# A change to a kernel

A Trainium2 kernel in raw Bass. Each change is traced through the code before it is run; then its result is given, and at the end why.

## The inputs

From the reference program:

~~~python
D_MODEL = 1024
BATCH = 1
SEQ = 512
DEPTH = 1
HEAD_DIM = 64
A_HEADS = D_MODEL // 128
B_HEADS = D_MODEL // 256
C_HEADS = D_MODEL // 256
A_DIM = A_HEADS * HEAD_DIM
B_DIM = B_HEADS * HEAD_DIM
C_DIM = C_HEADS * HEAD_DIM
D_MIX = A_DIM + B_DIM + C_DIM
IN_SPLITS = (A_DIM, A_DIM, A_DIM, A_HEADS, 2 * B_DIM, B_DIM, B_HEADS, B_HEADS, B_DIM, C_DIM, C_DIM, C_DIM, C_DIM)
IN_WIDTH = 3 * A_DIM + A_HEADS + 4 * B_DIM + 2 * B_HEADS + 4 * C_DIM
Q_BLOCK = 128
MLSTM_CHUNK = 64
HGRN_CHUNK = 16
MLSTM_CONV = 4
FFN_CONV = 3
D_FF = ((8 * D_MODEL // 3 + 255) // 256) * 256
EPS = 1e-6
ROPE_THETA = 10000.0
NORM_EPS = 1e-6
DIFF_HEADS = 4
DIFF_HEAD_DIM = 64
DIFF_V_DIM = 2 * DIFF_HEAD_DIM
DIFF_WIDTH = DIFF_HEADS * DIFF_V_DIM
DIFF_QK_COLS = DIFF_HEADS * 2 * DIFF_HEAD_DIM
MLA_HEADS = 4
MLA_NOPE = 128
MLA_ROPE = 64
MLA_V = 128
MLA_Q_RANK = 384
MLA_KV_RANK = 256
MLA_WIDTH = MLA_HEADS * MLA_V
IN_COLS = sum(SPLIT_SIZES)
_drawn_inputs = setup_inputs
def setup_inputs(seed=0):
    out = dict(first_inputs(seed))
    for name, value in second_inputs(seed + 1).items():
        if name != "x":
            out[name + "_2"] = value
    return out
def setup_inputs(seed=0):
    import zlib
    import numpy as np
    out = dict(_drawn_inputs(seed))
    spreads = {}
    factors = {'a_q_g': 5.184,
     'a_k_g': 5.099,
     'out_g': 4.174,
     'norm_ffn_g': 4.647,
     'ffn_conv_b': 4.396,
     'norm_in_2': 3.403,
     'diff_lambda_q1_2': 43.584,
     'diff_lambda_q2_2': 8.0,
     'diff_lambda_k2_2': 8.0,
     'diff_subln_2': 22.538,
     'mla_q_norm_2': 8.0,
     'mla_kv_norm_2': 8.0,
     'diff_lambda_k1_2': 8.0}
    for name, (base, spread) in spreads.items():
        noise = np.random.default_rng([zlib.crc32(name.encode()), seed]).standard_normal(out[name].shape)
        drawn = base * np.exp(spread * noise) if base else spread * noise
        out[name] = __import__('jax').numpy.asarray(drawn.astype(out[name].dtype))
    for name, factor in factors.items():
        out[name] = (out[name] * factor).astype(out[name].dtype)
    return out
~~~

## The kernel

This version passes the check below. Parts that the changes do not touch are left out, as marked.

~~~python
from contextlib import ExitStack
import numpy as np
import concourse.bass as bass
from concourse import mybir
F32 = mybir.dt.float32
F32R = mybir.dt.float32r
BF16 = mybir.dt.bfloat16
I32 = mybir.dt.int32
ACT = mybir.ActivationFunctionType
ALU = mybir.AluOpType
AX = mybir.AxisListType
P = 128
T = 512
NB = T // P
D = 1024
KD = D // P
HD = 64
AH, BH, CH = 8, 4, 4
LC = 16
NC = T // LC
DFF = 2816
FT = DFF // P
FHALF = (12, FT - 12)
# ... lines 24 to 29 left out
FIRST = 3
KIB = 1024
OFF_AQ, OFF_AK, OFF_AV, OFF_AF, OFF_BQK, OFF_BV, OFF_BI, OFF_BF, OFF_BO, OFF_CQ, OFF_CF, OFF_CI, OFF_CG, _ = (
    int(v) for v in np.cumsum([0, 512, 512, 512, 8, 512, 256, 4, 4, 256, 256, 256, 256, 256]))
OFF_DQ, OFF_DK, OFF_DV, OFF_DG, OFF_CQ2, OFF_CKV, OFF_KR, OFF_MG, OFF_GD, OFF_GM, _ = (
    int(v) for v in np.cumsum([0, 512, 512, 512, 512, 384, 256, 64, 512, 1024, 1024]))
# ... lines 36 to 46 left out
NCC = sum(n for _, n in CCOL.values())
# ... lines 48 to 51 left out
        at, n = CCOL[name]
# ... lines 53 to 70 left out
def two_blocks(nc, x_d, w_in_d, b_in_d, w_gate_d, w_out_d, w_up_d, w_down_d, pos_d, w_in2_d, lam_d, w_uq_d, w_ukv_d,
               w_pd_d, w_pm_d, w_out2_d, g_mix_d, g_fin_d, par_d, con_d, out_d):
    ctx = ExitStack()
    with ctx:
        base = 1152
        def sb(name, shape, dt, kib):
            return nc.alloc_sbuf_tensor_at(name, shape, dt, offset=base + int(round(kib * KIB)))
# ... lines 78 to 82 left out
        act_step, dve_step = (sem(n) for n in ("act_step", "dve_step"))
# ... lines 84 to 87 left out
        gate_ln, gate_m, gate_rows, gate_cols, gate_cols_out, negC_ready = (
            sem(n) for n in ("gate_ln", "gate_m", "gate_rows", "gate_cols", "gate_cols_out", "negC_ready"))
        hg_a, hg_a_used, hg_q, hg_att_s, hg_kdT_mm, hg_kdT_s = (
            sem(n) for n in ("hg_a", "hg_a_used", "hg_q", "hg_att_s", "hg_kdT_mm", "hg_kdT_s"))
        hg_vx, hg_u_mm, hg_u_s, hg_scan, hg_rep_mm, hg_dm, hg_in_mm, hg_o_mm, hg_n, hg_done = (
            sem(n) for n in ("hg_vx", "hg_u_mm", "hg_u_s", "hg_scan", "hg_rep_mm", "hg_dm", "hg_in_mm", "hg_o_mm", "hg_n", "hg_done"))
        nrm_sq, nrm_mm, nrm_rs, nrm_done, qk_done = (sem(n) for n in ("nrm_sq", "nrm_mm", "nrm_rs", "nrm_done", "qk_done"))
        conv_b, qkB_ready, ml_m_mm, ml_w, ml_e, ml_s_mm, ml_p, ml_o_mm, ml_o_s = (
# ... lines 96 to 99 left out
        ya_sq, ya_var, ya_rs, ya_n, ya_hi, ys_hi, y_lo = (sem(n) for n in ("ya_sq", "ya_var", "ya_rs", "ya_n", "ya_hi", "ys_hi", "y_lo"))
        n_sq, n_acc, n_mm, n_rs, col_mm, n_hi, n_lo = (sem(n) for n in ("n_sq", "n_acc", "n_mm", "n_rs", "col_mm", "n_hi", "n_lo"))
# ... lines 102 to 109 left out
        lat_sq, lat_rs, lat_t, lat_hi, lat_lo = (sem(n) for n in ("lat_sq", "lat_rs", "lat_t", "lat_hi", "lat_lo"))
# ... lines 111 to 124 left out
        con = sb("con", [P, NCC], F32, 96)
# ... lines 126 to 130 left out
        M = 104
        xtok = sb("xtok", [P, NB, D], F32, M + 28)
        htok = sb("htok", [P, NB, D], F32, M + 44)
# ... lines 134 to 142 stand in the diff
        qT = sb("qT", [P, 4, T], F32, M + 28)
        kT = sb("kT", [P, 4, T], F32, M + 36)
# ... lines 145 to 147 left out
        bv = sb("bv", [P, NB, BH, HD + 1], F32, M + 68.25)
        bo = sb("bo", [P, 2, T], F32, M + 72.5)
        cq = sb("cq", [P, 2, NC, LC + 1], F32, M + 76.5)
# ... lines 151 to 157 left out
        g2 = sb("g2", [96, T], F32, M + 104.75)
# ... lines 159 to 165 left out
        PM = [sb(f"PM{i}", [P, 1280], F32, M + 5 * i) for i in range(2)]
# ... lines 167 to 227 left out
        bank = [ctx.enter_context(nc.psum_tensor(f"bank{i}", [P, T], F32)) for i in range(6)]
        def cc(name, r=slice(0, P)):
            at, n = CCOL[name]
            return con[r, at:at + n]
# ... lines 232 to 245 left out
        colB = sm(32)
# ... lines 247 to 262 left out
        def chunk(name, *areas):
            parts, at = [], 0
# ... lines 265 to 274 left out
        tile_at = {}
        last_use = {}
        def tile(name, of=None):
            tile_at[name] = len(tiles)
            tiles.append(name)
            if of is not None:
                last_use[chunk_of[of]] = len(tiles) - 1
# ... lines 282 to 291 left out
        order = []
        def stage(*s):
            order.append(s)
# ... lines 295 to 302 left out
        def in_chunk(name, at):
            chunk(name, k_in[:, :, at:at + 256])
        for i in range(2):
# ... lines 306 to 315 stand in the diff
            for i in range(2):
                in_chunk(f"{kind}{i}", at + 256 * i)
        def in_tile(kind, i, of):
            if (kind, i) in tile_at:
                last_use[chunk_of[of]] = tile_at[kind, i]
# ... lines 321 to 417 stand in the diff
            chunk(f"wo_a{half}", k_out[:, 0:4, 512 * half:512 * half + 512])
        fox = [(qb, h) for qb in range(NB) for h in range(AH)]
        def attention(name, heads, norm, fill_at):
            n = NB * heads
            for u in range(n + 8):
# ... lines 423 to 441 left out
                for f in fill_at.get(u, []):
                    if f[0] in no_tile:
                        stage(*f)
                    elif len(f) == 3 and isinstance(f[2], int):
                        begin(*f)
                    elif len(f) == 3:
                        in_tile(*f)
# ... lines 449 to 464 stand in the diff
            stage("n_sq", 0, j)
            if j < KD // 2:
                stage("n_split", 0, j)
        stage("n_last", 0)
        for j in range(KD // 2, KD):
            stage("n_split", 0, j)
# ... lines 471 to 479 stand in the diff
            k0, nk = half * FHALF[0], FHALF[half]
            for j in range(KD):
                chunk(f"down{half}{j}", k_down[:, k0:k0 + nk, P * j:P * j + P])
# ... lines 483 to 499 left out
        for kind, at in (("dq", OFF_DQ), ("dk", OFF_DK), ("dv", OFF_DV)):
# ... lines 501 to 549 left out
        planned, order = order, []
        due = {last_use[c - FIRST]: c for c in range(FIRST, len(chunks))}
# ... lines 552 to 560 stand in the diff
        assert not due and not late
        landed = []
        for c, (name, parts, n) in enumerate(chunks):
            landed.append((landed[c - 2] if c >= 2 else 0) + 16 * sum(len(sources) for _, _, _, sources in parts))
# ... lines 565 to 575 left out
        def at_ring(name):
            return ring[tile_at[name] % 2]
        def v3(ap, b):
            return ap.rearrange("p (a b) -> p a b", b=b)
        def nslot(i, j):
            return (j + KD // 2) % KD if i == 0 else j
# ... lines 582 to 590 stand in the diff
        def _(sp):
            x_b = x_d.rearrange("(b p) d -> p b d", p=P)
            for b in range(NB):
                sp.dma_start(xtok[:, b, :], x_b[:, b, :]).then_inc(x_in[b], 16)
                if b == 0:
                    sp.dma_start(con[:, 0:P + 1], con_d[:, 0:P + 1]).then_inc(con_in, 16)
# ... lines 597 to 625 left out
        def _(pool):
# ... lines 627 to 637 left out
        def _(pe):
# ... lines 639 to 651 left out
            def open_bank(name):
                n = tile_at[name]
                if n >= 2:
                    pe.wait_ge(ring_free[n % 2], n // 2)
                return ring[n % 2]
            def channels(name, of, col, acts, nk=KD, part=0, before=None, turn=0, begun=0, until=None):
                out = at_ring(name) if begun else open_bank(name)
                wh, wl = weights(of, part)
                ah, al = acts
                pairs = [((wh[:, k, col:col + P], wl[:, k, col:col + P]), (ah[:, (k + turn) % KD, :], al[:, (k + turn) % KD, :]))
                         for k in range(begun, until or nk)]
                mm = product(out[:], pairs, before=before, first=(begun == 0), last=until is None)
                if until is None:
                    mm.then_inc(tile_done, 1)
            def tokens(name, of, i, acts, begun=0, until=2):
                out = at_ring(name) if begun else open_bank(name)
                wh, wl = weights(of)
                ah, al = acts
                for s in range(begun, until):
                    b = 2 * i + s
                    pairs = [((ah[:, k, b * P:b * P + P], al[:, k, b * P:b * P + P]), (wh[:, k, :], wl[:, k, :])) for k in range(KD)]
                    mm = product(out[:, 256 * s:256 * s + 256], pairs)
                if until == 2:
                    mm.then_inc(tile_done, 1)
# ... lines 676 to 681 left out
            for s in order:
# ... lines 683 to 696 left out
                elif kind in ("c_f", "c_q", "c_g", "b_o", "gates"):
                    def split(k):
# ... lines 699 to 721 stand in the diff
                    first = 0 if n == 0 else j
# ... lines 723 to 729 stand in the diff
                    pe.wait_ge(hg_q, 1)
# ... lines 731 to 733 left out
                elif kind == "hg_rep":
# ... lines 735 to 745 stand in the diff
                elif kind == "hg_u":
# ... lines 747 to 749 left out
                    pe.wait_ge(hg_vx, n + 1)
                    if n >= 2:
                        pe.wait_ge(hg_u_s, n - 1)
                    for hh in range(2):
                        mm = pe.matmul(bank[4 + n % 2][64 * hh:64 * hh + 64, :], kdT[:, p, b, 64 * hh:64 * hh + 64],
                                       Vx[2 * (n % 2) + hh][:], start=True, stop=True)
                    mm.then_inc(hg_u_mm, 1)
                elif kind == "hg_in":
                    p = s[1]
# ... lines 759 to 765 stand in the diff
                            mm = pe.matmul(bank[hh][r, b * P:b * P + P], ci[:, b, (2 * p + hh) * HD:(2 * p + hh + 1) * HD],
                                           Dm[hh][:, b, :], start=(b == 0), stop=False)
                    mm.then_inc(hg_in_mm, 1)
                elif kind == "hg_o":
                    p, b = s[1:]
                    pe.wait_ge(hg_scan, p + 1)
# ... lines 772 to 805 stand in the diff
                    h = s[1]
                    pe.wait_ge(ml_p, 4 * h + 4)
                    if h >= 1:
# ... lines 809 to 815 stand in the diff
                elif kind == "yb":
                    p = s[1]
                    out = open_bank(("yb", p))
# ... lines 819 to 852 left out
                elif kind == "fox_v":
# ... lines 854 to 858 left out
                    if qb % 2 == 0 and h % 4 == 0:
                        of = ("a_v", 2 * (h // 4) + qb // 2)
# ... lines 861 to 868 left out
                elif kind == "ya":
                    qb = s[1]
                    out = open_bank(("ya", qb))
                    pe.wait_ge(ya_n, qb + 1)
# ... lines 873 to 892 stand in the diff
                elif kind == "wo_b":
# ... lines 894 to 904 left out
                elif kind == "n_sum":
# ... lines 906 to 909 left out
                    pe.matmul(bank[0][:], cc("ones"), sacc[:], start=True, stop=True).then_inc(n_mm, 1)
                elif kind == "rs_col":
                    pe.wait_ge(n_rs, 2)
                    for b in range(NB):
                        mm = pe.matmul(bank[5][:, b:b + 1], rsn[:, b * P:b * P + P], con[:, 0:1], start=True, stop=True)
# ... lines 915 to 922 stand in the diff
                    def first(k):
                        pe.wait_ge(hid_lo, k0 + k + 1)
                    out = open_bank(s)
                    wh, wl = weights(f"down{half}{j}")
                    product(out[:], [((wh[:, k, :], wl[:, k, :]), (hidH[:, (k0 + k) % HSLOT, :], hidL[:, (k0 + k) % HSLOT, :]))
                                     for k in range(nk)], before=first if j == 0 else None).then_inc(tile_done, 1)
                elif kind in ("dq", "dk", "dg", "mg", "gd", "gm"):
                    def first(k):
                        pe.wait_ge(n_lo, KD + k + 1)
# ... lines 932 to 946 left out
                elif kind in ("qn", "qr", "kn"):
# ... lines 948 to 960 left out
                    first = 3 if kind == "kn" else 0
                    product(out[:], [(w, (latH[first + k][:], latL[first + k][:])) for k, w in enumerate(st)]).then_inc(tile_done, 1)
                elif kind == "mv":
# ... lines 964 to 966 left out
                    of = [w.rearrange("p k (h n) -> p k h n", h=4) for w in (wh, wl)]
# ... lines 968 to 1054 left out
                    def first(k):
                        pe.wait_ge(m_lo, k + 1)
# ... lines 1057 to 1066 left out
        def _(act):
# ... lines 1068 to 1073 left out
            def A(out, src, func, **more):
                home = {ACT.Exp: "natural_log_exp_and_others", ACT.Ln: "natural_log_exp_and_others", ACT.Silu: "silu_and_others",
                        ACT.Sin: "silu_and_others", ACT.Sigmoid: "sigmoid_and_others"}.get(func)
                if home is not None and home != loaded[0]:
                    loaded[0] = home
                    act.preload_act_table_set(home)
                return act.activation(out, src, func, **more)
            for s in order:
# ... lines 1082 to 1111 left out
                elif kind == "c_q":
                    p = s[1]
                    act.wait_ge(tile_done, upto(s))
                    A(cq[:, p, :, 0:LC], v3(at_ring(s)[:], LC), ACT.Silu, bias=pc("b_cq", p)).then_inc(bank_free(s), 1)
                elif kind == "c_g":
                    act.wait_ge(tile_done, upto(s))
                    A(cg[:, s[1], :], at_ring(s)[:], ACT.Silu, bias=pc("b_cg", s[1])).then_inc(bank_free(s), 1)
                elif kind == "b_o":
                    act.wait_ge(tile_done, upto(s))
                    A(bo[:, s[1], :], at_ring(s)[:], ACT.Sigmoid, bias=pc("b_bo", s[1])).then_inc(bank_free(s), 1)
# ... lines 1122 to 1128 stand in the diff
                    A(g1[:], g1[:], ACT.Exp, scale=-1.0).then_inc(act_step, 1)
                    act.wait_ge(act_step, step())
                    A(g1[:], g1[:], ACT.Ln, bias=1.0).then_inc(gate_ln, 1)
                elif kind == "gate_exp":
                    act.wait_ge(gate_m, 1)
                    A(g3[32:36, :], g3[32:36, :], ACT.Exp, scale=-1.0).then_inc(gate_rows, 1)
# ... lines 1135 to 1139 left out
                elif kind == "hg_att_out":
                    act.wait_ge(hg_a_used, LC)
                    act.wait_ge(hg_q, 1)
                    A(attS[:], bank[0][:], ACT.Identity).then_inc(hg_att_s, 1)
                elif kind == "hg_kdT":
                    p = s[1]
                    act.wait_ge(hg_kdT_mm, p + 1)
                    A(kdT[:, p].rearrange("p b d -> p (b d)"), bank[4 + p][:], ACT.Identity).then_inc(hg_kdT_s, 1)
                elif kind == "hg_u":
# ... lines 1149 to 1157 stand in the diff
                    if n >= 2:
                        act.wait_ge(nrm_done, n - 1)
                    if kind == "hg_sq":
                        act.wait_ge(hg_o_mm, i + 1)
                        for hh in range(2):
# ... lines 1163 to 1165 left out
                    else:
                        src = (qT if i < 4 else kT)[:, i % 4, :]
                        of = ("a_q" if i < 4 else "a_k", i % 4)
                        act.wait_ge(bank_free(of), drains(of))
                        A(scr[n % 2][:], src, ACT.Square).then_inc(nrm_sq, 1)
                elif kind in ("hg_y", "qk_norm"):
                    n = s[1] + (2 if kind == "qk_norm" else 0)
                    act.wait_ge(nrm_mm, n + 1)
                    A(scr[n % 2][:], nrm_bank(n)[:], ACT.Ln, bias=cc("eps"), scale=1.0 / HD).then_inc(act_step, 1)
                    act.wait_ge(act_step, step())
                    A(scr[n % 2][:], scr[n % 2][:], ACT.Exp, scale=-0.5).then_inc(nrm_rs, 1)
# ... lines 1177 to 1186 stand in the diff
                    act.wait_ge(act_step, step())
                    A(rsB, msB, ACT.Exp, scale=-0.5).then_inc(yb_rs, 1)
# ... lines 1189 to 1211 left out
                elif kind == "y_split":
                    i = s[1]
                    src = (bo if i < 2 else cg)[:, i % 2, :]
# ... lines 1215 to 1218 left out
                        act.wait_ge(tile_done, upto(("a_v", 3)))
# ... lines 1220 to 1224 left out
                elif kind == "n_sq":
                    i, j = s[1:]
                    src = ("wo_a", j) if i == 0 else ("down", 1, j)
                    act.wait_ge(bank_free(src), drains(src))
                    before = (KD - 1) * i + max(j - 2, 0)
# ... lines 1230 to 1391 left out
        def _(dve):
# ... lines 1393 to 1396 left out
            TT, TS, STT, CP = dve.tensor_tensor, dve.tensor_scalar, dve.scalar_tensor_tensor, dve.tensor_copy
# ... lines 1398 to 1402 left out
            for s in order:
# ... lines 1404 to 1498 left out
                elif kind == "decay":
# ... lines 1500 to 1503 left out
                    for part in range(3):
                        CP(negT[:], negC[:]).then_inc(dve_step, 1)
                        dve.wait_ge(dve_step, step())
                        CP(negB[32 * part:32 * part + 8, :], negT[:]).then_inc(negC_ready, 1)
                        dve.wait_ge(negC_ready, part + 1)
                        if part < 2:
                            TT(negC[:], negC[:], negT[:], ALU.subtract).then_inc(dve_step, 1)
# ... lines 1511 to 1528 stand in the diff
                    dve.wait_ge(hg_a, n + 1)
                    m = LC + 1 - j
                    ins = TT(q64[:, :, j:LC + 1], q64[:, :, j:LC + 1], f64[:, :, j:j + 1].broadcast_to([P, 64, m]), ALU.mult)
# ... lines 1532 to 1540 left out
                elif kind == "hg_rep":
                    p, hh = s[1:]
# ... lines 1543 to 1547 left out
                elif kind == "hg_vx":
# ... lines 1549 to 1552 left out
                    of = ("c_i", b // 2)
# ... lines 1554 to 1560 left out
                    ins.then_inc(hg_vx, 1)
                elif kind == "hg_scan":
                    p = s[1]
                    CP(Gx[:], cq[:, p, :, LC:LC + 1].rearrange("p c o -> p o c").broadcast_to([P, HD // 2, NC])).then_inc(dve_step, 1)
                    dve.wait_ge(dve_step, step())
# ... lines 1566 to 1572 stand in the diff
                            dve.wait_ge(dve_step, step())
                    ins.then_inc(hg_scan, 1)
                    dve.wait_ge(hg_scan, p + 1)
                elif kind == "hg_y":
                    p = s[1]
                    dve.wait_ge(nrm_rs, p + 1)
# ... lines 1579 to 1585 left out
                elif kind == "conv":
# ... lines 1587 to 1590 left out
                    dve.wait_ge(bank_free(("b_qk", t)), drains(("b_qk", t)))
                    TS(qkB[:, t, :], bqk[:, t, 0:T], pc("w_bconv", t), None, ALU.mult).then_inc(dve_step, 1)
                    dve.wait_ge(dve_step, step())
                    for k in range(1, 4):
                        ins = STT(qkB[:, t, :], bqk[:, t, k:k + T], pc("w_bconv", 4 * k + t), qkB[:, t, :], ALU.mult, ALU.add)
                        if k < 3:
# ... lines 1597 to 1620 stand in the diff
                    dve.wait_ge(ml_o_mm, h + 1)
                    CP(Oh[:].rearrange("p b e -> p (b e)"), bank[3][:, 0:260]).then_inc(ml_o_s, 1)
                    dve.wait_ge(ml_o_s, h + 1)
                    den = Oh[:, :, HD:HD + 1].rearrange("p b o -> p (b o)")
# ... lines 1625 to 1684 left out
                elif kind == "ya":
# ... lines 1686 to 1689 left out
                    TT(yt[:], v3(at_ring(s)[:], P), wide(pc("g_out", 0, 4), P), ALU.mult).then_inc(bank_free(s), 1)
                elif kind == "ya_l":
                    qb = s[1]
                    dve.wait_ge(ya_hi, qb + 1)
# ... lines 1694 to 1700 stand in the diff
                elif kind == "wo_a":
                    j = s[1]
                    dve.wait_ge(tile_done, upto(s))
                    dve.wait_ge(bank_free(("wo_b", j)), drains(("wo_b", j)))
                    TT(xT[:, j, :], xT[:, j, :], at_ring(s)[:], ALU.add).then_inc(bank_free(s), 1)
# ... lines 1706 to 1712 left out
                elif kind == "n_split":
                    i, j = s[1:]
                    src = ("wo_a", j) if i == 0 else ("down", 1, j)
# ... lines 1716 to 1978 left out
        at, n = PCOL[name]
# ... lines 1980 to 1983 left out
    for name, at, n in (("b_aq", OFF_AQ, 512), ("b_ak", OFF_AK, 512), ("b_bqk", OFF_BQK, 512), ("b_bo", OFF_BO, 256),
                        ("b_cq", OFF_CQ, 256), ("b_cf", OFF_CF, 256), ("b_cg", OFF_CG, 256)):
# ... lines 1986 to 1996 left out
    for row, at, n in ((0, OFF_AF, AH), (32, OFF_BI, BH), (64, OFF_BF, BH)):
# ... lines 1998 to 2015 left out
~~~

## The check

Each version is built for the chip and then run in the instruction-level simulator with its race detector on. The run must end, and the outputs must be finite and agree with the reference within bounds. A version can fail by a data race, a semaphore race, a deadlock, NaN or inf, wrong values, a read of memory that it has not written, or a refusal by the build. The simulator fills memory that was never written with NaN and refuses most reads of bytes that still belong to an earlier tile.

## Change 1, to the kernel above

~~~diff
--- before.py
+++ after.py
@@ -134,9 +134,9 @@
         zeros = sb("zeros", [P, T], BF16, M + 113.75)
         sqx = sb("sqx", [P, NB, D], F32, M + 12)
         gmix = sb("gmix", [P, D], F32, M)
-        U = sb("U", [P, HD, NC], F32, M)
+        U = [sb(f"U{i}", [P, HD, NC], F32, M + 44 * i) for i in range(2)]
         Gx = sb("Gx", [P, HD // 2, NC], F32, M + 8)
-        Ab = [sb(f"Ab{i}", [P, 2, T], F32, M + 12 + 4 * i) for i in range(2)]
+        Ab = [sb(f"Ab{i}", [P, 2, T], F32, M + (12, 16, 28, 32)[i]) for i in range(4)]
         Vx = [sb(f"Vx{i}", [P, 8, HD], F32, M + 12 + 2 * i) for i in range(4)]
         kd = sb("kd", [P, 2, NC, LC], F32, M + 20)
         kdT = sb("kdT", [P, 2, NB, P], F32, M + 24)
@@ -306,10 +306,10 @@
             chunk(f"c_f{i}", k_in[:, :, OFF_CF + P * i:OFF_CF + P * i + P])
         in_chunk("c_q", OFF_CQ)
         chunk("gates", w_gate_d)
+        in_chunk("c_i", OFF_CI)
         for i in range(2):
             in_chunk(f"b_qk{i}", OFF_BQK + 256 * i)
         in_chunk("c_g", OFF_CG)
-        in_chunk("c_i", OFF_CI)
         in_chunk("b_o", OFF_BO)
         in_chunk("b_v", OFF_BV)
         for kind, at in (("a_q", OFF_AQ), ("a_k", OFF_AK), ("a_v", OFF_AV)):
@@ -321,97 +321,121 @@
             else:
                 tile((kind, i), of)
             stage(kind, i)
-        def begin(kind, i, part):
-            if part == 0:
+        begun = {}
+        def begin(kind, i, until):
+            if (kind, i) not in begun:
                 tile((kind, i))
-            stage("begin", kind, i, part)
+            stage("begin", kind, i, begun.get((kind, i), 0), until)
+            begun[kind, i] = until
         att = iter(range(LC - 1, -1, -1))
+        def each(kind, *parts):
+            for p, b in parts:
+                stage(kind, p, b)
+        def first_half(kind, i, of):
+            begin(kind, i, 1 if kind in ("c_i", "b_v", "a_v") else KD // 2)
+        def two_halves(kind, i, of, between=(), after=()):
+            first_half(kind, i, of)
+            for s in between:
+                stage(*s)
+            in_tile(kind, i, of)
+            for s in after:
+                stage(*s)
+        def products(n):
+            for _ in range(n):
+                stage("hg_att", next(att))
         in_tile("c_f", 0, "c_f0")
         in_tile("c_f", 1, "c_f1")
         in_tile("c_q", 0, "c_q")
         in_tile("c_q", 1, "c_q")
         stage("hg_begin")
-        def attend(n):
-            for _ in range(n):
-                stage("hg_att", next(att))
+        products(2)
         in_tile("gates", 0, "gates")
-        attend(2)
-        in_tile("b_qk", 0, "b_qk0")
-        attend(3)
-        in_tile("b_qk", 1, "b_qk0")
-        attend(3)
-        in_tile("b_qk", 2, "b_qk1")
-        attend(3)
-        in_tile("b_qk", 3, "b_qk1")
-        attend(3)
-        in_tile("c_g", 0, "c_g")
-        attend(2)
-        in_tile("c_g", 1, "c_g")
+        products(1)
+        stage("gate_ln")
+        windows = iter(range(LC - 1, -1, -1))
+        for kind, i, of in (("c_i", 0, "c_i"), ("c_i", 1, "c_i"), ("b_qk", 0, "b_qk0"), ("b_qk", 1, "b_qk0"),
+                            ("b_qk", 2, "b_qk1"), ("b_qk", 3, "b_qk1"), ("c_g", 0, "c_g"), ("c_g", 1, "c_g")):
+            first_half(kind, i, of)
+            stage("hg_win", next(windows))
+            if (kind, i) < ("c_g", 0) or kind == "c_i" or (kind, i) == ("c_g", 0):
+                products(1)
+            in_tile(kind, i, of)
+            stage("hg_win", next(windows))
+            if kind != "c_g":
+                products(1)
+            if (kind, i) == ("b_qk", 3):
+                stage("conv", 0)
+            if (kind, i) == ("c_g", 0):
+                stage("conv", 1)
+        stage("hg_att_out")
+        first_half("b_o", 0, "b_o")
+        each("hg_kdT", (0, 0), (1, 0))
+        each("hg_vx", (0, 0), (0, 1))
+        in_tile("b_o", 0, "b_o")
+        stage("conv", 2)
+        first_half("b_o", 1, "b_o")
+        each("hg_u", (0, 0), (0, 1))
+        each("hg_vx", (0, 2), (0, 3))
+        each("hg_rep", (0, 0), (0, 1))
+        in_tile("b_o", 1, "b_o")
+        each("hg_u", (0, 2), (0, 3))
+        each("hg_vx", (1, 0), (1, 1))
+        stage("hg_scan", 0)
+        stage("conv", 3)
+        stage("conv_act")
+        first_half("b_v", 0, "b_v")
+        stage("hg_in", 0)
+        in_tile("b_v", 0, "b_v")
+        each("hg_o", (0, 0), (0, 1))
+        each("hg_u", (1, 0), (1, 1))
+        each("hg_vx", (1, 2), (1, 3))
+        first_half("b_v", 1, "b_v")
+        each("hg_o", (0, 2), (0, 3))
+        stage("hg_sq", 0)
+        in_tile("b_v", 1, "b_v")
+        each("hg_u", (1, 2), (1, 3))
+        stage("hg_scan", 1)
+        each("hg_rep", (1, 0), (1, 1))
+        first_half("a_q", 0, "a_q0")
+        stage("hg_y", 0)
+        in_tile("a_q", 0, "a_q0")
         stage("gate_math")
-        stage("hg_att_out")
-        stage("hg_kdT", 0)
-        stage("hg_kdT", 1)
-        in_tile("c_i", 0, "c_i")
+        first_half("a_q", 1, "a_q0")
+        stage("hg_in", 1)
+        each("hg_o", (1, 0))
         stage("gate_exp")
-        def each(kind, p, parts):
-            for i in parts:
-                stage(kind, p, i)
-        each("hg_vx", 0, (0, 1))
-        in_tile("c_i", 1, "c_i")
-        each("hg_u", 0, (0, 1))
-        each("hg_vx", 0, (2, 3))
-        in_tile("b_o", 0, "b_o")
+        in_tile("a_q", 1, "a_q0")
+        each("hg_o", (1, 1))
+        first_half("a_q", 2, "a_q1")
+        each("hg_o", (1, 2), (1, 3))
+        stage("hg_sq", 1)
+        in_tile("a_q", 2, "a_q1")
         stage("gate_cols")
-        each("hg_u", 0, (2, 3))
-        each("hg_rep", 0, (0, 1))
-        stage("hg_scan", 0)
-        stage("conv", 0)
-        in_tile("b_o", 1, "b_o")
-        each("hg_vx", 1, (0, 1))
-        stage("hg_in", 0)
-        each("hg_o", 0, (0, 1))
-        begin("b_v", 0, 0)
-        each("hg_o", 0, (2, 3))
-        stage("hg_sq", 0)
-        stage("conv", 1)
-        in_tile("b_v", 0, "b_v")
-        stage("hg_y", 0)
-        each("hg_u", 1, (0, 1))
-        each("hg_vx", 1, (2, 3))
-        stage("conv", 2)
-        in_tile("b_v", 1, "b_v")
-        each("hg_u", 1, (2, 3))
-        each("hg_rep", 1, (0, 1))
-        stage("hg_scan", 1)
-        stage("conv", 3)
-        stage("decay")
-        in_tile("a_q", 0, "a_q0")
-        stage("conv_act")
-        for part in range(3):
-            begin("a_q", 1, part)
-            if part == 0:
-                stage("hg_in", 1)
-            each("hg_o", 1, ((0,), (1,), (2, 3))[part])
-        stage("hg_sq", 1)
-        in_tile("a_q", 1, "a_q0")
         stage("hg_y", 1)
         stage("qk_sq", 0)
-        rest = [("a_q", 2, "a_q1"), ("a_q", 3, "a_q1")] + [("a_k", i, f"a_k{i // 2}") for i in range(4)]
-        rest += [("a_v", i, f"a_v{i // 2}") for i in (0, 2)]
-        for i, (kind, t, of) in enumerate(rest):
-            in_tile(kind, t, of)
+        def norm(i):
             stage("qk_norm", i)
             if i + 1 < 8:
                 stage("qk_sq", i + 1)
-            if 1 <= i <= BH:
-                stage("ml_o", i - 1)
-            if i < BH:
-                stage("ml", i)
-            if i == BH + 1:
-                stage("yb_norm")
-            if i >= BH + 2:
-                tile(("yb", i - BH - 2))
-                stage("yb", i - BH - 2)
+        for h, (kind, i, of) in enumerate([("a_q", 3, "a_q1")] + [("a_k", i, f"a_k{i // 2}") for i in range(4)]):
+            first_half(kind, i, of)
+            if h < BH:
+                stage("ml_m", h)
+            in_tile(kind, i, of)
+            if h >= 1:
+                stage("ml_o", h - 1)
+            if h < BH:
+                stage("ml_s", h)
+                norm(h)
+        stage("decay")
+        norm(4)
+        first_half("a_v", 0, "a_v0")
+        norm(5)
+        stage("yb_norm")
+        in_tile("a_v", 0, "a_v0")
+        norm(6)
+        first_half("a_v", 2, "a_v1")
+        norm(7)
         for half in range(2):
             chunk(f"wo_b{half}", k_out[:, 4:8, 512 * half:512 * half + 512])
         for half in range(2):
@@ -449,16 +473,17 @@
                     else:
                         tile(f)
                         stage(*f)
-        no_tile = ("y_split", "gate_act", "lat_t")
+        no_tile = ("y_split", "y_low", "gate_act", "lat_t")
         def wo_b(*js):
             return [("wo_b", j, f"wo_b{j // 4}") for j in js]
         attention("fox", AH, "ya", {
-            1: [("a_v", 1, 0)], 2: [("a_v", 1, "a_v0")], 3: [("a_v", 3, 0)], 4: [("a_v", 3, "a_v1"), ("y_split", 0)],
-            5: [("y_split", 1)], 6: [("wo_b", 0, 0), ("y_split", 2)], 7: [("y_split", 3)], 8: [("wo_b", 0, 1)], 9: wo_b(0),
-            10: [("wo_b", 1, 0)], 11: [("wo_b", 1, 1)], 13: wo_b(1), 14: [("wo_b", 2, 0)], 15: [("wo_b", 2, 1)], 16: wo_b(2),
-            17: [("wo_b", 3, 0)], 18: [("wo_b", 3, 1)], 19: wo_b(3), 22: [("wo_b", 4, 0)], 23: [("wo_b", 4, 1)], 24: wo_b(4),
-            34: [("wo_b", 5, 0), ("wo_b", 5, 1)], 36: wo_b(5) + [("wo_b", 6, 0), ("wo_b", 6, 1)], 37: wo_b(6),
-            38: [("wo_b", 7, 0), ("wo_b", 7, 1)] + wo_b(7)})
+            1: [("a_v", 2, "a_v1"), ("yb", 0), ("yb", 1), ("a_v", 1, 1)], 2: [("a_v", 1, "a_v0")], 3: [("a_v", 3, 1)],
+            4: [("y_split", 0), ("a_v", 3, "a_v1")], 5: [("y_low", 0), ("y_split", 1)], 6: [("y_low", 1), ("y_split", 2)],
+            7: [("y_low", 2), ("y_split", 3), ("wo_b", 0, 2)], 8: [("y_low", 3)], 9: [("wo_b", 0, 4)] + wo_b(0),
+            10: [("wo_b", 1, 2)], 11: [("wo_b", 1, 4)], 13: wo_b(1), 14: [("wo_b", 2, 2)], 15: [("wo_b", 2, 4)], 16: wo_b(2),
+            17: [("wo_b", 3, 2)], 18: [("wo_b", 3, 4)], 19: wo_b(3), 22: [("wo_b", 4, 2)], 23: [("wo_b", 4, 4)], 24: wo_b(4),
+            34: [("wo_b", 5, 2), ("wo_b", 5, 4)], 36: wo_b(5) + [("wo_b", 6, 2), ("wo_b", 6, 4)], 37: wo_b(6),
+            38: [("wo_b", 7, 2), ("wo_b", 7, 4)] + wo_b(7)})
         for j in range(KD):
             tile(("wo_a", j), f"wo_a{j // 4}")
             stage("wo_a", j)
@@ -471,9 +496,11 @@
         def up_pair(c):
             for kind, at in (("gate", 0), ("up", DFF)):
                 chunk(f"{kind}{c}", k_up[:, :, at + 256 * c:at + 256 * c + 256])
+                if (kind, c) == ("gate", 0):
+                    for i in range(2):
+                        begin(kind, i, KD // 2)
                 for i in (2 * c, 2 * c + 1):
-                    tile((kind, i), f"{kind}{c}")
-                    stage(kind, i)
+                    in_tile(kind, i, f"{kind}{c}")
                     if (kind, i) == ("gate", 0):
                         stage("n_sum", 0)
         def down_half(half):
@@ -552,9 +579,11 @@
         late = []
         for s in planned:
             order.append(s)
-            order += late
-            late = []
-            if s[0] != "begin" and s in tile_at and tile_at[s] in due:
+            drained = s[0] != "begin" and s in tile_at
+            if drained:
+                order += late
+                late = []
+            if drained and tile_at[s] in due:
                 c = due.pop(tile_at[s])
                 order.append(("w_hi", c))
                 late.append(("w_lo", c))
@@ -582,9 +611,10 @@
         def x_bank(b, half):
             return (ring + bank)[2 * b + half]
         def nrm_bank(n):
-            return bank[4 if n >= 1 else 2]
+            return bank[4]
+        SEG = (0, 512, 896, 1152)
         def score(b):
-            return (bank[1][:, 0:T], bank[2][:, 0:T - P], bank[5][:, 0:T - 2 * P], bank[2][:, T - P:T])[b]
+            return (bank[1][:, 0:T], bank[2][:, 0:T - P], bank[5][:, 0:T - 2 * P], bank[5][:, T - 2 * P:T - P])[b]
         HG = {("u", p, b): p * NB + b for p in range(2) for b in range(NB)}
         block = ctx.enter_context(nc.Block())
         @block.sync
@@ -699,23 +729,24 @@
                         if k % (KD // 2) == 0:
                             pe.wait_ge(h_lo, 2 * NB - 1 + k // (KD // 2))
                     if kind == "c_f":
-                        channels(s, f"c_f{s[1]}", 0, act, before=split if s[1] == 0 else None)
+                        channels(s, f"c_f{s[1]}", 0, act, before=split if s[1] == 0 else None, begun=begun.get(s, 0))
                     else:
-                        channels(s, kind, P * s[1], act)
+                        channels(s, kind, P * s[1], act, begun=begun.get(s, 0))
                 elif kind in ("b_qk", "a_q", "a_k"):
-                    channels((kind, s[1]), f"{kind}{s[1] // 2}", P * (s[1] % 2), act, begun=6 if s == ("a_q", 1) else 0)
+                    channels(s, f"{kind}{s[1] // 2}", P * (s[1] % 2), act, begun=begun.get(s, 0))
                 elif kind in ("c_i", "b_v"):
-                    tokens((kind, s[1]), kind, s[1], act, begun=1 if s == ("b_v", 0) else 0)
+                    tokens(s, kind, s[1], act, begun=begun.get(s, 0))
                 elif kind == "a_v":
-                    tokens((kind, s[1]), f"a_v{s[1] // 2}", s[1] % 2, act, begun=s[1] % 2)
+                    tokens(s, f"a_v{s[1] // 2}", s[1] % 2, act, begun=begun.get(s, 0))
                 elif kind == "gate_cols":
                     pe.wait_ge(gate_rows, 2)
+                    pe.wait_ge(hg_dm, 4)
                     for n, src in enumerate((g1, g3)):
                         for b in range(NB):
-                            mm = pe.transpose(bank[2][:, 16 * n + 4 * b:16 * n + 4 * b + 4], src[32:36, b * P:b * P + P],
+                            mm = pe.transpose(bank[3][:, 16 * n + 4 * b:16 * n + 4 * b + 4], src[32:36, b * P:b * P + P],
                                               con[32:36, 32:36])
                     mm.then_inc(gate_cols, 1)
-                elif kind == "hg_att":
+                elif kind == "hg_win":
                     j = s[1]
                     n = LC - 1 - j
                     pe.wait_ge(hg_a, n + 1)
@@ -723,7 +754,7 @@
                     row = CCOL["win"][0] + LC - 1 - j
                     for p in range(2):
                         mm = pe.matmul(v3(bank[0][64 * p:64 * p + 64, :], LC)[:, :, first:], con[:, row:row + 64],
-                                       v3(Ab[n % 2][:, p, :], LC)[:, :, first:], start=(n == 0), stop=(n == LC - 1))
+                                       v3(Ab[n % 4][:, p, :], LC)[:, :, first:], start=(n == 0), stop=(n == LC - 1))
                     mm.then_inc(hg_a_used, 1)
                 elif kind == "hg_kdT":
                     p = s[1]
@@ -735,11 +766,8 @@
                     p, hh = s[1:]
                     n = 2 * p + hh
                     pe.wait_ge(hg_att_s, 1)
-                    if n == 0:
-                        pe.wait_ge(gate_cols_out, 1)
                     if n >= 2:
                         pe.wait_ge(hg_dm, n - 1)
-                        pe.wait_ge(nrm_rs, 1)
                     at = slice(32 * n, 32 * n + LC)
                     pe.matmul(bank[2 + hh][:], cc("rep", at), attS[at, :],
                               start=True, stop=True).then_inc(hg_rep_mm, 1)
@@ -759,7 +787,6 @@
                     pe.wait_ge(hg_dm, 2 * p + 2)
                     if p == 1:
                         pe.wait_ge(hg_n, 2)
-                        pe.wait_ge(nrm_rs, 1)
                     for b in range(NB):
                         for hh in range(2):
                             r = slice(64 * hh, 64 * hh + 64)
@@ -772,34 +799,37 @@
                     for c in range(max(8 * b, 1), 8 * b + 8):
                         for hh in range(2):
                             r = slice(64 * hh, 64 * hh + 64)
-                            mm = pe.matmul(bank[hh][r, c * LC:c * LC + LC], U[r, :, c - 1], cq[r, p, c, 0:LC],
+                            mm = pe.matmul(bank[hh][r, c * LC:c * LC + LC], U[p][r, :, c - 1], cq[r, p, c, 0:LC],
                                            start=False, stop=(c == NC - 1))
                     if b == NB - 1:
                         mm.then_inc(hg_o_mm, 1)
                 elif kind in ("hg_y", "qk_norm"):
                     n = s[1] + (2 if kind == "qk_norm" else 0)
                     pe.wait_ge(nrm_sq, n + 1)
-                    if n == 1:
+                    if n == 0:
                         pe.wait_ge(hg_u_s, 2 * NB)
-                    if n >= 2:
+                    else:
                         pe.wait_ge(nrm_rs, n)
                     pe.matmul(nrm_bank(n)[:], cc("blk"), scr[n % 2][:], start=True, stop=True).then_inc(nrm_mm, 1)
-                elif kind == "ml":
+                elif kind == "ml_m":
+                    h = s[1]
+                    if h == 0:
+                        pe.wait_ge(hg_done, 2)
+                        pe.wait_ge(gate_rows, 2)
+                    else:
+                        pe.wait_ge(ml_w, 4 * h)
+                    pe.matmul(bank[0][:], con[32:36, 32 + h:33 + h].broadcast_to([4, P]), g2[32:36, :],
+                              start=True, stop=True).then_inc(ml_m_mm, 1)
+                elif kind == "ml_s":
                     h = s[1]
                     r = slice(64 * (h % 2), 64 * (h % 2) + 64)
                     if h == 0:
-                        pe.wait_ge(hg_done, 2)
                         pe.wait_ge(hg_dm, 4)
                         pe.wait_ge(hg_u_s, 2 * NB)
                         pe.wait_ge(qkB_ready, 1)
-                        pe.wait_ge(gate_rows, 2)
-                    if h >= 1:
-                        pe.wait_ge(ml_w, 4 * h)
-                    pe.matmul(bank[0][:], con[32:36, 32 + h:33 + h].broadcast_to([4, P]), g2[32:36, :],
-                              start=True, stop=True).then_inc(ml_m_mm, 1)
+                    else:
+                        pe.wait_ge(ml_p, 4 * h)
                     for b in range(NB):
-                        if h >= 1:
-                            pe.wait_ge(ml_p, 4 * h)
                         pe.matmul(score(b), qkB[r, 2 + h // 2, b * P:b * P + P], qkB[r, h // 2, b * P:T],
                                   start=True, stop=True).then_inc(ml_s_mm, 1)
                 elif kind == "ml_o":
@@ -809,7 +839,7 @@
                         pe.wait_ge(ml_o_s, h)
                     for tb in range(NB):
                         for b in range(tb + 1):
-                            at = (0, 512, 896, 1152)[b] + (tb - b) * P
+                            at = SEG[b] + (tb - b) * P
                             mm = pe.matmul(bank[3][:, 65 * tb:65 * tb + 65], PM[h % 2][:, at:at + P], bv[:, b, h, :],
                                            start=(b == 0), stop=(b == tb))
                     mm.then_inc(ml_o_mm, 1)
@@ -873,20 +903,25 @@
                     for j in range(4):
                         mm = pe.transpose(out[:, j * P:j * P + P], on[:, 2 * j:2 * j + 2, :], ident)
                     mm.then_inc(tile_done, 1)
-                elif kind == "begin" and s[1] == "a_v":
-                    tokens(s[1:3], f"a_v{s[2] // 2}", s[2] % 2, act, until=1)
-                elif kind == "begin" and s[1] == "b_v":
-                    tokens(s[1:3], "b_v", s[2], act, until=1)
-                elif kind == "begin" and s[1] == "a_q":
-                    channels(s[1:3], f"a_q{s[2] // 2}", P * (s[2] % 2), act, begun=2 * s[3], until=2 * s[3] + 2)
+                elif kind == "begin" and s[1] in ("a_v", "b_v", "c_i"):
+                    of = f"a_v{s[2] // 2}" if s[1] == "a_v" else s[1]
+                    tokens(s[1:3], of, s[2] % 2, act, begun=s[3], until=s[4])
+                elif kind == "begin" and s[1] in ("b_qk", "a_q", "a_k"):
+                    channels(s[1:3], f"{s[1]}{s[2] // 2}", P * (s[2] % 2), act, begun=s[3], until=s[4])
+                elif kind == "begin" and s[1] in ("c_f", "c_q", "c_g", "b_o", "gates"):
+                    channels(s[1:3], f"c_f{s[2]}" if s[1] == "c_f" else s[1], 0 if s[1] == "c_f" else P * s[2], act, begun=s[3], until=s[4])
+                elif kind == "begin" and s[1] == "gate":
+                    def first(k):
+                        pe.wait_ge(n_lo, k + 1)
+                    channels(s[1:3], "gate0", P * s[2], act, before=first, turn=KD // 2, begun=s[3], until=s[4])
                 elif kind == "begin":
-                    _, name, j, part = s
-                    out = at_ring((name, j)) if part else open_bank((name, j))
+                    _, name, j, k0, k1 = s
+                    out = at_ring((name, j)) if k0 else open_bank((name, j))
                     if j == 0:
-                        pe.wait_ge(y_lo, 2 * part + 2)
+                        pe.wait_ge(y_lo, k1)
                     wh, wl = weights(f"wo_b{j // 4}")
                     col = P * (j % 4)
-                    for k in (2 * part, 2 * part + 1):
+                    for k in range(k0, k1):
                         pe.matmul(out[:], wh[:, k, col:col + P], hH[:, 4 + k, :], start=(k == 0), stop=False)
                         pe.matmul(out[:], wh[:, k, col:col + P], hL[:, 4 + k, :], start=False, stop=False)
                         pe.matmul(out[:], wl[:, k, col:col + P], hH[:, 4 + k, :], start=False, stop=False)
@@ -915,8 +950,9 @@
                     mm.then_inc(col_mm, 1)
                 elif kind in ("gate", "up"):
                     def first(k):
-                        pe.wait_ge(n_lo, k + 1)
-                    channels(s, f"{kind}{s[1] // 2}", P * (s[1] % 2), act, before=first if s == ("gate", 0) else None, turn=KD // 2)
+                        pe.wait_ge(n_lo, KD // 2 + k + 1)
+                    channels(s, f"{kind}{s[1] // 2}", P * (s[1] % 2), act, before=first if s == ("gate", 0) else None, turn=KD // 2,
+                             begun=begun.get(s, 0))
                 elif kind == "down":
                     half, j = s[1:]
                     k0, nk = half * FHALF[0], FHALF[half]
@@ -1122,7 +1158,7 @@
                 elif kind == "gates":
                     act.wait_ge(tile_done, upto(s))
                     A(gz[:], at_ring(s)[0:96, :], ACT.Identity, bias=pc("b_gate", r=slice(0, 96))).then_inc(bank_free(s), 1)
-                elif kind == "gate_math":
+                elif kind == "gate_ln":
                     act.wait_ge(bank_free(("gates", 0)), drains(("gates", 0)))
                     A(g1[:], gz[:], ACT.Abs).then_inc(act_step, 1)
                     act.wait_ge(act_step, step())
@@ -1149,9 +1185,7 @@
                     p, b = s[1:]
                     n = HG["u", p, b]
                     act.wait_ge(hg_u_mm, n + 1)
-                    if p == 1:
-                        act.wait_ge(hg_o_mm, 1)
-                    A(U[:, :, 8 * b:8 * b + 8], bank[4 + n % 2][:].rearrange("p (c e) -> p e c", e=HD), ACT.Identity).then_inc(hg_u_s, 1)
+                    A(U[p][:, :, 8 * b:8 * b + 8], bank[4 + n % 2][:].rearrange("p (c e) -> p e c", e=HD), ACT.Identity).then_inc(hg_u_s, 1)
                 elif kind in ("hg_sq", "qk_sq"):
                     i = s[1]
                     n = i + (2 if kind == "qk_sq" else 0)
@@ -1177,10 +1211,12 @@
                 elif kind == "conv_act":
                     act.wait_ge(conv_b, 4)
                     A(qkB[:], qkB[:], ACT.Silu).then_inc(qkB_ready, 1)
-                elif kind == "ml":
+                elif kind == "ml_m":
                     h = s[1]
-                    act.wait_ge(ml_w, 4 * h + 4)
-                    A(PM[h % 2][:], PM[h % 2][:], ACT.Exp).then_inc(ml_e, 1)
+                    for b in range(NB):
+                        act.wait_ge(ml_w, 4 * h + b + 1)
+                        seg = PM[h % 2][:, SEG[b]:SEG[b] + T - P * b]
+                        A(seg, seg, ACT.Exp).then_inc(ml_e, 1)
                 elif kind == "yb_norm":
                     act.wait_ge(yb_var, 1)
                     A(msB, msB, ACT.Ln).then_inc(act_step, 1)
@@ -1511,18 +1547,18 @@
                             dve.wait_ge(dve_step, step())
                 elif kind == "gate_cols":
                     dve.wait_ge(gate_cols, 1)
-                    CP(colB, bank[2][:, 0:32]).then_inc(gate_cols_out, 1)
+                    CP(colB, bank[3][:, 0:32]).then_inc(gate_cols_out, 1)
                 elif kind == "hg_att":
                     j = s[1]
                     n = LC - 1 - j
-                    if n >= 2:
-                        dve.wait_ge(hg_a_used, n - 1)
+                    if n >= 4:
+                        dve.wait_ge(hg_a_used, n - 3)
                     q64 = cq[:].rearrange("p h c t -> p (h c) t")
                     f64 = cf[:].rearrange("p h c t -> p (h c) t")
                     k64 = ck[:].rearrange("p h c t -> p (h c) t")
                     d64 = kd[:].rearrange("p h c t -> p (h c) t")
                     t0 = 0 if n == 0 else j
-                    TT(Ab[n % 2][:].rearrange("p h (c t) -> p (h c) t", t=LC)[:, :, t0:], q64[:, :, t0:LC],
+                    TT(Ab[n % 4][:].rearrange("p h (c t) -> p (h c) t", t=LC)[:, :, t0:], q64[:, :, t0:LC],
                        k64[:, :, j:j + 1].broadcast_to([P, 64, LC - t0]), ALU.mult).then_inc(hg_a, 1)
                     TT(d64[:, :, j:j + 1], q64[:, :, LC:LC + 1], k64[:, :, j:j + 1], ALU.mult).then_inc(dve_step, 1)
                     dve.wait_ge(dve_step, step())
@@ -1566,7 +1602,7 @@
                     dve.wait_ge(hg_u_s, NB * (p + 1))
                     g = Gx[:].rearrange("p e c -> p (e c)")
                     for e in range(2):
-                        u = U[:, 32 * e:32 * e + 32, :].rearrange("p e c -> p (e c)")
+                        u = U[p][:, 32 * e:32 * e + 32, :].rearrange("p e c -> p (e c)")
                         ins = dve.tensor_tensor_scan(u, g, u, 0.0, ALU.mult, ALU.add)
                         if e == 0:
                             ins.then_inc(dve_step, 1)
@@ -1597,24 +1633,25 @@
                             ins.then_inc(dve_step, 1)
                             dve.wait_ge(dve_step, step())
                     ins.then_inc(conv_b, 1)
-                elif kind == "ml":
+                elif kind == "ml_m":
                     h = s[1]
-                    segs = (0, 512, 896, 1152)
                     dve.wait_ge(ml_m_mm, h + 1)
                     if h >= 2:
                         dve.wait_ge(ml_o_mm, h - 1)
                     for b in range(NB):
                         w = T - P * b
-                        TS(PM[h % 2][:, segs[b]:segs[b] + w], bank[0][:, b * P:T], colB[:, 4 * b + h:4 * b + h + 1], 0.0,
+                        TS(PM[h % 2][:, SEG[b]:SEG[b] + w], bank[0][:, b * P:T], colB[:, 4 * b + h:4 * b + h + 1], 0.0,
                            ALU.add, ALU.min).then_inc(ml_w, 1)
-                    dve.wait_ge(ml_e, h + 1)
                     for b in range(NB):
-                        TT(PM[h % 2][:, segs[b]:segs[b] + P], PM[h % 2][:, segs[b]:segs[b] + P], cc("tri"), ALU.mult).then_inc(dve_step, 1)
+                        dve.wait_ge(ml_e, 4 * h + b + 1)
+                        TT(PM[h % 2][:, SEG[b]:SEG[b] + P], PM[h % 2][:, SEG[b]:SEG[b] + P], cc("tri"), ALU.mult).then_inc(dve_step, 1)
                         dve.wait_ge(dve_step, step())
+                elif kind == "ml_s":
+                    h = s[1]
                     for b in range(NB):
                         w = T - P * b
-                        dve.wait_ge(ml_s_mm, 4 * h + 4)
-                        seg = PM[h % 2][:, segs[b]:segs[b] + w]
+                        dve.wait_ge(ml_s_mm, 4 * h + (1, 2, 4, 4)[b])
+                        seg = PM[h % 2][:, SEG[b]:SEG[b] + w]
                         STT(seg, score(b), HD ** -0.5, seg, ALU.mult, ALU.mult).then_inc(ml_p, 1)
                 elif kind == "ml_o":
                     h = s[1]
@@ -1694,7 +1731,7 @@
                     t = slice(qb * P, qb * P + P)
                     low(hH[:, 0:4, t], yt[:], hL[:, 0:4, t]).then_inc(y_lo, 1)
                     dve.wait_ge(y_lo, 4 + qb + 1)
-                elif kind == "y_split":
+                elif kind == "y_low":
                     i = s[1]
                     dve.wait_ge(ys_hi, i + 1)
                     low(hH[:, 4 + i, :], (bo if i < 2 else cg)[:, i % 2, :], hL[:, 4 + i, :]).then_inc(y_lo, 1)
~~~

### Trace

1. Hunks in order.
 - Buffers: `U` becomes two 8 KiB tiles at M and M+44. `Ab` becomes four 4 KiB tiles at M+12, 16, 28 and 32.
 - Chunks: `c_i` moves before `b_qk`.
 - Stage plan: `begin(kind, i, until)`, `first_half`, new `hg_win`, `gate_ln`, `ml_m`, `ml_s`, `y_low`. `decay`, `yb`, `gate_cols`, `hg_rep` move.
 - Fox fills and `up_pair` use the new begins. `late` is flushed only behind a drained tile.
 - Banks: `nrm_bank` is always bank 4. `score(3)` is in bank 5. `gate_cols` is in bank 3.
 - Waits removed: `gate_cols_out` and `nrm_rs` in `hg_rep`, `nrm_rs` in `hg_in`, `hg_o_mm` in ACT `hg_u`.
 - `ml_e` counts four per head. The `Ab` wait becomes `n - 3`.

2. Product and window counts. There are 2 + 1 products before the loop. The eight first halves give one each except `("c_g", 1)`, so 7. The second halves give 6. The total is 16 = LC, so `next(att)` never runs dry. Windows: 8 × 2 = 16. Window 0 stands after 3 products. Window 12 stands after 15, and product 15 follows it before window 13. No window precedes its own product.

3. Does `Ab[n % 4]` get overwritten early? Product 4 waits `hg_a_used` ≥ 1, which is window 0. Product 15 waits 12, which is window 11, the reader of slot 3. That closes it, and those windows are staged earlier on PE, so there is no cycle.

4. `Ab[2]`, `Ab[3]` cover M+28..36, shared with `xtok` and `qT`. The first `a_q` drain needs `tile_done` from a PE tile behind all windows; TensorE matmuls complete in program order, so those reads are over. The last reads of `xtok` belong to the prologue, whose lines are left out. `DVE` starts products only behind the `c_f` and `c_q` tiles.

5. `U[1]` covers M+44..52, above `kT` (M+36..44) and in dead `htok`. What lies there in lines 145 to 147 is left out. ACT writes `U[1]` from `hg_u(1,0)`, and PE reads it in `hg_o(1,*)` before any `a_v` tile. A value drained from an `a_v` tile would be safe. A constant placed there earlier would not, and no printed line shows one. U[0] against `PM`: PE `ml_m` waits `hg_done` 2 before DVE writes `PM[0]`.

6. Partial tiles. `channels` with begun 0, until 4 does k 0..3 with first and without last. The finish does k 4..7 with `first=False`, last, and the increment. `tokens` with until 1 closes the group for s = 0, then s = 1 starts anew in the other 256 columns. The second start clears has_written bits, but not data (the Trainium skill's PSUM page), and group 0 is complete. Does `tile_done` stay in index order? a_v 0, a_v 2, yb 0, yb 1, a_v 1, a_v 3 are opened and finished in that order, and so are gate 0 and gate 1.

7. Gate 0: the begin waits `n_lo, k + 1`. The finish waits `n_lo, KD // 2 + k + 1`. This is right if `product` passes a local index, as `down` uses it with `k0 + k + 1`. With turn 4, k = 0 reads slot 4, which `nslot(0, 0)` gives.

8. HGRN banks. `hg_u` uses banks 4 and 5. Norm n = 0 waits `hg_u_s` ≥ 8 and is staged behind `hg_u(1,3)`. Norm n waits `nrm_rs` n, so ACT has read bank 4. `hg_rep` waits `hg_dm` n − 1, and no norm now uses bank 2. `hg_in(1)` waits `hg_n` 2, which comes behind DVE's `nrm_rs` 1, so ACT's square is over. Without `hg_o_mm`, ACT writes `U[1]` while PE reads `U[0]`: disjoint.

9. `gate_cols` writes bank 3 behind `hg_dm` 4, so all rep reads are over; `hg_rep(1,1)` is staged before it. `gate_rows` 2 comes from earlier stages. Does anything order DVE's `colB` write before `TS` reads it? No `gate_cols_out` wait is printed any more. The copy is followed in the DVE FIFO by `hg_y` 1, whose completion feeds `hg_done` 2. PE `ml_m` waits on that, and DVE then waits `ml_m_mm` 1. The cross-engine chain covers a strict FIFO engine. `ml_o` writes bank 3 only after `ml_p` 4, also behind that copy.

10. mLSTM, head 0: PE `ml_m` writes bank 0. DVE makes four `ml_w`. ACT takes segments b with `ml_w` 4h + b + 1 and gives `ml_e`. DVE masks each segment after `ml_e` 4h + b + 1. Head 3 ends at 16 on both. PE rewrites bank 0 behind `ml_w` 4h. Score waits are 1, 2, 4, 4: b = 2 and 3 share bank 5, so waiting 4 keeps PE writes off DVE's read. b = 0 reads bank 1 while PE writes bank 2 or 5. The next head waits `ml_p` 4h. `PM[h % 2]` for h = 2 waits `ml_o_mm` 1, staged in turn h = 1.

11. Norms: `qk_sq(i + 1)` for i = 3 reads a_k 0, drained at turn 1. i = 6 reads a_k 3, drained at turn 4.

12. `y_lo`: `y_low` 0..3 give 1..4, and wo_b begins wait k1 = 2 and 4, staged at u = 7 and 9 behind `y_low` 2 and 3. `ya_l` 0 waits 5, so it must follow u = 8. The lags in the attention body are left out; unit 7 must pass score, exp, value, norm and transpose first. ACT `y_split` 0 waits a_v 3, which PE finishes at the same u without ACT's later work.

13. Weight splits: w_lo(c) now follows the next drained tile. c_i is chunk 4: w_hi after c_f 1, w_lo after c_q 0. Chunk 8 (b_o): after b_qk 1, then b_qk 2. Chunk 16: after a_k 3, then a_v 0. Each precedes its first begin. Later fill lists are left out.

14. `yb` 0 and 1 now stand inside fox u = 1, and u = 0 work may run before them. Whether fox buffers lie over the yb source is left out. `c_i` drains earlier into `ci`, whose address is also left out.

15. Every printed count, bank and wait closes. The riskiest new access is DVE's read of `colB` without `gate_cols_out`, closed by `pe.wait_ge(hg_done, 2)` before `ml_m_mm`. Residual risk lies in unseen tenants of M+44..52 and in yb inside fox. The forecast is that the version passes.

Verdict before the run: it passes the check (chance of passing: 66 in 100).

### Result

The version passed the check. It also gave the right result on a Trainium2 chip.

## Why change 1 passed

A near version failed with a data race:

~~~text
PsumBankConflict: PSUM bank conflict (core 0): DVE READ(bank2) and the earlier PE WRITE(bank2) both use PSUM bank 4, partitions 0-31, and nothing orders them: the earlier instruction is PE instruction #884 and engine DVE is only synchronized with PE instructions through #882.
Prior Instruction I-1474 :  PE Matmult out=[dt.float32@bank2_set+384:[[512, 128], [1, 128]]] in=[dt.float32@qkB_87_set+384:[[2048, 64], [1, 128]], dt.float32@qkB_87_set+1408:[[2048, 64], [1, 128]]] start_tensor_calc=True stop_tensor_calc=True tile_size=(64, 128) tile_position=(0, 0)  update:S[ml_s_mm]++1
[cut]
~~~

From that version to this one:

~~~diff
--- before.py
+++ after.py
@@ -615,5 +615,5 @@
         SEG = (0, 512, 896, 1152)
         def score(b):
-            return (bank[1][:, 0:T], bank[2][:, 0:T - P], bank[5][:, 0:T - 2 * P], bank[2][:, T - P:T])[b]
+            return (bank[1][:, 0:T], bank[2][:, 0:T - P], bank[5][:, 0:T - 2 * P], bank[5][:, T - 2 * P:T - P])[b]
         HG = {("u", p, b): p * NB + b for p in range(2) for b in range(NB)}
         block = ctx.enter_context(nc.Block())
@@ -1651,5 +1651,5 @@
                     for b in range(NB):
                         w = T - P * b
-                        dve.wait_ge(ml_s_mm, 4 * h + b + 1)
+                        dve.wait_ge(ml_s_mm, 4 * h + (1, 2, 4, 4)[b])
                         seg = PM[h % 2][:, SEG[b]:SEG[b] + w]
                         STT(seg, score(b), HD ** -0.5, seg, ALU.mult, ALU.mult).then_inc(ml_p, 1)
~~~

The easiest place to break is the overlap of PE score writes with DVE score reads in `ml_s`. The kernel before the change also kept `score(3)` in bank 2 beside `score(1)`, but DVE then waited for all four scores with `dve.wait_ge(ml_s_mm, 4 * h + 4)`.

The near version waited only `4 * h + b + 1`. At head 0, b = 1, DVE read bank 2 after waiting for two scores only, and nothing ordered that read against PE's write of columns 384 to 511 of that bank as `score(3)`. The message shows this write as PE #884, `bank2_set+384`, with DVE synchronized only through #882. Its operands `qkB+384` and `qkB+1408` fit head 0, b = 3. The reading DVE instruction is not printed; it is likely the b = 1 `STT`.

This version puts `score(3)` in `bank[5][:, T - 2 * P:T - P]`, columns 256 to 383, beside `score(2)` in columns 0 to 255. The wait `(1, 2, 4, 4)[b]` holds both bank 5 reads until both writes are done. The reads of banks 1 and 2 then run only beside writes to other banks. The next head's scores wait `ml_p` ≥ 4h.

The deciding rule is in the Trainium skill's PSUM page and in the message: two engines on one bank and quadrant must be ordered even when their columns differ.

The trace in hindsight. Step 10 decided it. It gives the waits 1, 2, 4, 4, puts b = 2 and 3 in bank 5, and says the wait of 4 keeps PE writes off DVE's read. Those are the two lines in which the near version differs. Step 15 ranked the `colB` read as riskier; no run tests that ranking.

Steps 4, 5, 7, 8, 9, 12, 13 and 14 rest partly on left-out lines: the tenants of M+44 to M+52, the index `product` passes, who increments `hg_n` and `hg_done`, the attention lags, and the yb and `ci` buffers. The pass shows no detected fault there. The `Vx` tiles lying over `Ab[0]` and `Ab[1]` were not traced, and their waits are left out.

To carry over. When a wait for a whole group of PSUM writes is split into one wait per piece, list the bank of every piece. A reader must wait for the group's last write into its bank and quadrant, or the later writes there must wait for the reader, even where the columns are disjoint.
